# A change to a kernel

A Trainium2 kernel in Tile. Each change is traced through the code before it is run; then its result is given, and at the end why.

## The inputs

From the reference program:

~~~python
D_MODEL = 1024
BATCH = 1
SEQ = 1024
DEPTH = 2
N_MIXERS = 2
N_A_LAYERS = (DEPTH + 1) // 2
N_B_LAYERS = DEPTH // 2
NORM_EPS = 1e-5
D_FF = 4 * D_MODEL
N_MOD = 6
S5_WIDTH = D_MODEL
S5_GROUP = 16
S5_GROUPS = S5_WIDTH // S5_GROUP
S5_STATE = 64
S5_CHUNK = 128
S5_DT_MIN = 0.001
S5_DT_MAX = 0.1
M2_D_INNER = 2 * D_MODEL
M2_HEADDIM = 64
M2_HEADS = M2_D_INNER // M2_HEADDIM
M2_GROUPS = 4
M2_HPG = M2_HEADS // M2_GROUPS
M2_STATE = 128
M2_CONV = 4
M2_CHUNK = 128
M2_CONV_DIM = M2_D_INNER + 2 * M2_GROUPS * M2_STATE
M2_IN_DIM = M2_D_INNER + M2_CONV_DIM + M2_HEADS
M2_DT_MIN = 0.001
M2_DT_MAX = 0.1
kernel_name = 'hybrid_s5_ssd_adaln_trunk'
~~~

The reference program's inputs, by name, type and shape:

~~~text
x: float32 [1, 1024, 1024]
c: float32 [1, 1024]
ada_w: float32 [2, 1024, 6144]
ada_b: float32 [2, 6144]
norm_mix_g: float32 [2, 1024]
norm_mlp_g: float32 [2, 1024]
mlp_w1: float32 [2, 1024, 4096]
mlp_w2: float32 [2, 4096, 1024]
s5_w_in: float32 [1, 1024, 1024]
s5_lambda_re: float32 [1, 64, 64]
s5_lambda_im: float32 [1, 64, 64]
s5_log_dt: float32 [1, 64]
s5_b_re: float32 [1, 64, 64, 16]
s5_b_im: float32 [1, 64, 64, 16]
s5_c_re: float32 [1, 64, 16, 64]
s5_c_im: float32 [1, 64, 16, 64]
s5_d: float32 [1, 1024]
s5_w_glu: float32 [1, 1024, 2048]
s5_b_glu: float32 [1, 2048]
m2_w_in: float32 [1, 1024, 5152]
m2_conv_w: float32 [1, 4, 3072]
m2_conv_b: float32 [1, 3072]
m2_dt_bias: float32 [1, 32]
m2_a_log: float32 [1, 32]
m2_d: float32 [1, 32]
m2_norm_g: float32 [1, 2048]
m2_w_out: float32 [1, 2048, 1024]
final_norm_g: float32 [1024]
~~~

## The kernel

This version passes the check below. Parts that the changes do not touch are left out, as marked.

~~~python
import math
import struct
from contextlib import ExitStack
from types import SimpleNamespace
import concourse.bass as bass
import concourse.tile as tile
from concourse import mybir
from concourse.masks import make_identity
from concourse._compat import with_exitstack
F32 = mybir.dt.float32
F32R = mybir.dt.float32r
I32 = mybir.dt.int32
AF = mybir.ActivationFunctionType
ALU = mybir.AluOpType
PSUM = bass.MemoryType.PSUM
DRAM = bass.MemoryType.DRAM
P = 128
D = 1024
L = 1024
HT = 512
KT = D // P
EARLY = 5
DOWN = "b11", "t3", "t2", "b22", "t1", "t4", "b21"
UPS = 14
EPS = 1e-5
MAGIC = 12582912.0
TWO_PI = 6.283185
C_ADAB = 0
C_GMIX = 96
C_GMLP = 112
C_GFIN = 128
C_BGLU = 136
C_CONVW = 152
C_CONVB = 248
C_D = 272
C_NG = 288
C_N = 304
def bits(v):
    return struct.unpack("I", struct.pack("f", v))[0]
def unbits(v):
    return struct.unpack("f", struct.pack("I", v))[0]
def half_of(half):
    return slice(half * HT, half * HT + HT)
def blk(i, n=P):
    return slice(i * n, i * n + n)
def psum(K):
    K.turn += 1
    i = K.turn % (6 if K.wide else 4)
    if i >= 4:
        return K.pw.tile([P, 512], F32, tag="pw", name="pd")
    return (K.ps if i < 2 or not K.psb else K.psb).tile([P, 512], F32, tag="ps", name="pd")
def psw(K):
    return K.pw.tile([P, 512], F32, tag="pw", name="pm")
def tmp(K, name):
    return K.tmp.tile([P, 512], F32, tag="t", bufs=6, name=name)
def split(K, hi, lo, src):
    K.nc.scalar.copy(hi, src)
    K.nc.vector.tensor_tensor(lo, src, hi.bitcast(F32), op=ALU.subtract)
def unit(K, src, n=1024):
    return unit_of(K, unit_raw(K, src, n), n)
def unit_raw(K, src, n=1024):
    raw = K.raw.tile([P, 1024], F32, tag="raw", name="raw")[:, 0:n]
    K.nc.sync.dma_start(raw, src)
    return raw
def unit_of(K, raw, n=1024):
    K.wturn = (K.wturn + 1) % len(K.wring)
    wt = K.wring[K.wturn]
    hi = wt.tile([P, 1024], F32R, tag="whi", name="whi")[:, 0:n]
    lo = wt.tile([P, 1024], F32R, tag="wlo", name="wlo")[:, 0:n]
    split(K, hi, lo, raw)
    return hi, lo
def unit_ring(K, *pools):
    K.wring, K.wturn = list(pools), -1
def mm3(K, ps, terms, start=True, stop=True, more=False):
    n = len(terms)
    for i, (wh, wl, xh, xl) in enumerate(terms):
        K.nc.tensor.matmul(ps, wh, xh, start=start and i == 0, stop=False, skip_group_check=more)
        K.nc.tensor.matmul(ps, wh, xl, start=False, stop=False, skip_group_check=more)
        K.nc.tensor.matmul(ps, wl, xh, start=False, stop=stop and i == n - 1, skip_group_check=more)
def project(K, u, h, half, p=None, ks=range(KT)):
    p = p or psum(K)
    wh, wl = u
    terms = [(wh[:, blk(k)], wl[:, blk(k)], *h[k][half]) for k in ks]
    mm3(K, p, terms, ks[0] == 0, ks[-1] == KT - 1)
    return p
def rsqrt(K, y, v):
    V = K.nc.vector
    n = v.shape[1]
    i = K.tmp.tile([P, n], I32, tag="rsi", name="rsi")
    t = K.tmp.tile([P, n], F32, tag="rst", name="rst")
# ... lines 91 to 98 left out
def pss(K):
    return K.pss.tile([P, 512], F32, tag="pss", name="pn")
def spread(K, y, bank=pss):
    pb = bank(K)
    for j in range(4):
        K.nc.tensor.matmul(pb[:, blk(j)], y[:, j:j + 1].to_broadcast([P, P]), K.ident, start=True, stop=True)
    return pb
def rstd_half(K, xs, bank=pss, between=lambda: None):
    nc = K.nc
    ss = tmp(K, "ss")
    for k, xa in enumerate(xs):
        if k == 0:
            nc.scalar.activation(ss, xa, AF.Square)
        else:
            sq = tmp(K, "sq")
            nc.scalar.activation(sq, xa, AF.Square)
            nc.vector.tensor_tensor(ss, ss, sq, op=ALU.add)
    pt = pss(K)
    for j in range(4):
        nc.tensor.matmul(pt[:, j:j + 1], ss[:, blk(j)], K.ones, start=True, stop=True)
    v = K.tmp.tile([P, 4], F32, tag="rsv", name="rsv")
    nc.vector.tensor_scalar(v, pt[:, 0:4], 1.0 / D, EPS, op0=ALU.mult, op1=ALU.add)
    y = K.tmp.tile([P, 4], F32, tag="rsy", name="rsy")
    rsqrt(K, y, v)
    between()
    return spread(K, y, bank)
def rstd_first(K, x, load):
    nc = K.nc
    pr = [psw(K), psw(K)]
    for k in range(KT):
        load(k)
        for f in range(2):
            sq = tmp(K, "sq")
            nc.scalar.activation(sq, x[k][f], AF.Square)
            nc.tensor.matmul(pr[f][0:1], K.ones, sq, start=k == 0, stop=k == KT - 1)
    pt = columns(K, pr, 8)
    v = K.tmp.tile([P, 8], F32, tag="rfv", name="rfv")
    nc.vector.tensor_scalar(v, pt[:, 0:8], 1.0 / D, EPS, op0=ALU.mult, op1=ALU.add)
    y = K.tmp.tile([P, 8], F32, tag="rfy", name="rfy")
    rsqrt(K, y, v)
    return [spread(K, y[:, f * 4:f * 4 + 4], psw) for f in range(2)]
def norm_steps(K, x, half, each, bank, order):
    nc = K.nc
    ss = K.br.tile([P, HT], F32, tag="ss", name="ss", bufs=1)
    for n, k in enumerate(order):
        if n == 0:
            nc.scalar.activation(ss, x[k][half], AF.Square)
        else:
            sq = tmp(K, "sq")
            nc.scalar.activation(sq, x[k][half], AF.Square)
            nc.vector.tensor_tensor(ss, ss, sq, op=ALU.add)
        yield
    yield
    pt = bank(K)
    for j in range(4):
        nc.tensor.matmul(pt[:, j:j + 1], ss[:, blk(j)], K.ones, start=True, stop=True)
    v = K.tmp.tile([P, 4], F32, tag="rsv", name="rsv")
    nc.vector.tensor_scalar(v, pt[:, 0:4], 1.0 / D, EPS, op0=ALU.mult, op1=ALU.add)
    y = K.tmp.tile([P, 4], F32, tag="rsy", name="rsy")
    rsqrt(K, y, v)
# ... lines 159 to 164 left out
def norm_tile(K, x, h, pb, G, sh):
    t = tmp(K, "nt")
    K.nc.vector.scalar_tensor_tensor(t, x, G, pb, op0=ALU.mult, op1=ALU.mult)
    shift_split(K, t, h, sh)
def shift_split(K, t, h, sh):
    hi, lo = h
    K.nc.scalar.activation(hi, t, AF.Identity, bias=sh)
    K.nc.vector.scalar_tensor_tensor(lo, t, sh, hi.bitcast(F32), op0=ALU.add, op1=ALU.subtract)
def h_tile(K, k, half, s, dtype=F32R):
    nm = f"h{k}{half}{'hl'[s]}"
    return K.hp.tile([P, HT], dtype, tag=nm, name=nm)
def h_half(K, h, half):
    for k in range(KT):
        h[k][half] = (h_tile(K, k, half, 0), h_tile(K, k, half, 1))
def h_new():
    return [[None, None] for _ in range(KT)]
def x_tiles(pool, order=range(KT)):
    x = h_new()
    for k in order:
        for f in range(2):
            x[k][f] = pool.tile([P, HT], F32, tag=f"x{k}{f}", name=f"x{k}{f}")
    return x
def x_load(K, x, src, ks=range(KT)):
    for k in ks:
        for f in range(2):
            K.nc.sync.dma_start(x[k][f], src[k, :, half_of(f)])
def together(main, other, ratio):
    for _ in main:
        for _ in range(ratio):
            next(other, None)
def drain(gen):
    for _ in gen:
        pass
def mod_rows(K, pool, c):
    nc = K.nc
    t = K.raw.tile([P, 1024], F32, tag="raw", name="craw")
    nc.sync.dma_start(t, c.to_broadcast([P, D]))
    K.cond = pool.tile([P, D], F32, name="cond")
    nc.scalar.activation(K.cond, t, AF.Tanh, scale=0.5)
    nc.vector.scalar_tensor_tensor(K.cond, K.cond, 1.0, t, op0=ALU.add, op1=ALU.mult)
def mod_setup(K):
    nc = K.nc
    cc, tc = K.tmp.tile([P, 8], F32, tag="cc", name="cc"), K.tmp.tile([P, 8], F32, tag="ct", name="ct")
    nc.sync.dma_start(cc, K.io.ccol)
    nc.scalar.activation(tc, cc, AF.Tanh, scale=0.5)
    K.condc = K.const.tile([P, 8], F32, name="condc")
    nc.vector.scalar_tensor_tensor(K.condc, tc, 1.0, cc, op0=ALU.add, op1=ALU.mult)
    K.mod = K.const.tile([P, 96], F32, name="mod")
    K.G = K.const.tile([P, 32], F32, name="G")
def mod_block(K, ada, i, j):
    nc = K.nc
    o = i * 48 + j * 8
    acc = K.tmp.tile([P, 8], F32, tag="macc", name="macc")
    for k in range(8):
        mod_dot(K, ada[i, j * 8 + k], acc[:, k:k + 1])
        if k < 7:
            yield
    m = K.mod[:, o:o + 8]
    nc.vector.scalar_tensor_tensor(
        m, acc, 0.5, K.cst[:, C_ADAB + o:C_ADAB + o + 8], op0=ALU.mult, op1=ALU.add
    )
    if j in (1, 4):
        s = i * 2 + (j == 4)
        g0 = (C_GMLP if j == 4 else C_GMIX) + i * 8
        nc.vector.scalar_tensor_tensor(
            K.G[:, s * 8:s * 8 + 8], m, 1.0, K.cst[:, g0:g0 + 8], op0=ALU.add, op1=ALU.mult
        )
    yield
def mod_dot(K, w, acc):
    pool, bufs = (K.adap, 2) if K.adap else (K.raw, 4)
    r = pool.tile([P, 1024], F32, tag="ada" if K.adap else "raw", name="ada", bufs=bufs)
    K.nc.sync.dma_start(r, w)
    K.nc.vector.scalar_tensor_tensor(r, r, 1.0, K.cond, op0=ALU.mult, op1=ALU.mult, accum_out=acc)
def columns(K, rows, n):
    nc = K.nc
    row = K.wt.tile([P, 1024], F32, tag="whi", name="row")
    for f, r in enumerate(rows):
        nc.scalar.copy(row[0:1, half_of(f)], r[0:1])
    pt = pss(K)
    for j in range(n):
        nc.tensor.matmul(pt[:, j:j + 1], row[0:1, blk(j)], K.ones[0:1], start=True, stop=True)
    return pt
def mod_shift(K, w):
    nc = K.nc
    rows = [psum(K), psum(K)]
    for k in range(KT):
        r = K.raw.tile([P, 1024], F32, tag="raw", name="ada")
        nc.sync.dma_start(r, w[k])
        for f in range(2):
            nc.tensor.matmul(
                rows[f][0:1], K.condc[:, k:k + 1], r[:, half_of(f)], start=k == 0, stop=k == KT - 1
            )
        yield
    pt = columns(K, rows, 8)
    nc.vector.scalar_tensor_tensor(
        K.mod[:, 0:8], pt[:, 0:8], 0.5, K.cst[:, C_ADAB:C_ADAB + 8], op0=ALU.mult, op1=ALU.add
    )
def mod_gate(K, ada, k):
    V = K.nc.vector
    acc = K.tmp.tile([P, 1], F32, tag="mac1", name="mac1")
    mod_dot(K, ada[0, 16 + k], acc)
    m = K.mod[:, 16 + k:17 + k]
    V.scalar_tensor_tensor(m, acc, 0.5, K.cst[:, C_ADAB + 16 + k:C_ADAB + 17 + k], op0=ALU.mult, op1=ALU.add)
    V.tensor_scalar(K.g1h[:, k:k + 1], m, 0.5, None, op0=ALU.mult)
def mods(K, ada, i, js):
    for j in js:
        yield from mod_block(K, ada, i, j)
def modv(K, i, j):
    return K.mod[:, i * 48 + j * 8:i * 48 + j * 8 + 8]
def up_save(K, x, half, save):
    for k in range(KT):
        K.nc.gpsimd.dma_start(save[k, :, half_of(half)], x[k][half])
def up_first(K, x, G, sh, save):
    nc, V = K.nc, K.nc.vector
    h = h_new()
    h_half(K, h, 0)
    up_save(K, x, 0, save)
    pb = rstd_half(K, [x[k][0] for k in range(KT)])
    for k in range(KT):
        t, (hi, lo) = x[k][0], h[k][0]
        V.scalar_tensor_tensor(t, t, G[:, k:k + 1], pb, op0=ALU.mult, op1=ALU.mult)
        nc.scalar.activation(hi, t, AF.Identity, bias=sh[:, k:k + 1])
        V.scalar_tensor_tensor(lo, t, sh[:, k:k + 1], hi.bitcast(F32), op0=ALU.add, op1=ALU.subtract)
    return SimpleNamespace(b11=[h[k][0] for k in range(4)], b21=[h[4 + k][0] for k in range(4)])
def up_second(K, pan, pool, x, G, sh, save):
    nc, V = K.nc, K.nc.vector
    def panel(nm):
        return [
            tuple(pool.tile([P, HT], F32R, tag=f"{nm}{j}{s}", name=f"{nm}{j}{s}") for s in "hl") for j in range(4)
        ]
# ... lines 295 to 298 left out
    dsh = K.tmp.tile([P, 4], F32, tag="dsh", name="dsh")
# ... lines 300 to 303 left out
    for j in range(4):
# ... lines 305 to 309 left out
        V.scalar_tensor_tensor(t2, t22, sh[:, 4 + j:5 + j], t11, op0=ALU.add, op1=ALU.subtract)
        split(K, *pan.t2[j], t2)
        V.scalar_tensor_tensor(t21, t21, sh[:, 4 + j:5 + j], t2, op0=ALU.add, op1=ALU.subtract)
        yield
    for j in range(4):
        t12, t22 = x[j][1], x[4 + j][1]
        V.scalar_tensor_tensor(t12, t22, dsh[:, j:j + 1], t12, op0=ALU.add, op1=ALU.subtract)
        split(K, *pan.t3[j], t12)
        if j % 2:
            yield
    for j in range(4):
        split(K, *pan.t1[j], x[j][0])
    yield
    for j in range(4):
        split(K, *pan.t4[j], x[4 + j][0])
    yield
    for j in range(4):
        shift_split(K, x[4 + j][1], pan.b22[j], sh[:, 4 + j:5 + j])
    yield
    yield
def of_pair(m):
    i = m // 2 * 4 + m % 2
    return i, i + 2
class Up:
    def __init__(self, K, w1, bscr, sscr, cscr):
        self.K, self.w1, self.bscr, self.sscr, self.cscr = K, w1, bscr, sscr, cscr
    def bank(self, m):
        K = self.K
        return (K.ps if m % 4 < 2 else K.psb).tile([P, 512], F32, tag="ps", name="px")
    def second_bank(self):
        return self.K.pw.tile([P, 512], F32, tag="pw", name="pv")
    def product(self, p, u, o, panel, start):
        w = [a[:, o:o + HT] for a in u]
        mm3(self.K, p, [(w[0][:, blk(j)], w[1][:, blk(j)], *panel[j]) for j in range(4)], start, more=True)
    def held(self, p, name, to=None):
        t = tmp(self.K, name)
        if to is None:
            self.K.nc.scalar.copy(t, p)
        else:
            self.K.nc.vector.tensor_tensor(t, to, p, op=ALU.add)
        return t
    def act(self, t, p=None, on_act=False):
        nc = self.K.nc
        if p is not None:
            nc.vector.tensor_tensor(t, t, p, op=ALU.add)
        if on_act:
            nc.scalar.activation(t, t, AF.Relu)
            nc.scalar.activation(t, t, AF.Square)
        else:
            nc.vector.scalar_tensor_tensor(t, t, 0.0, t, op0=ALU.max, op1=ALU.mult)
        return t
    def put(self, nm, m, t):
        self.K.nc.gpsimd.dma_start(self.bscr[DOWN.index(nm)][m // 2][m % 2], t)
    def minus(self, nm, m, a, b, to=None):
        t = to if to is not None else self.K.to.tile([P, HT], F32, tag="tt", name="tt", bufs=4)
        self.K.nc.vector.tensor_tensor(t, a, b, op=ALU.subtract)
        self.put(nm, m, t)
        return t
    def early(self, m, pan):
        nc = self.K.nc
        u0 = unit(self.K, self.w1[of_pair(m)[0]])
        X, Z = self.bank(m), self.second_bank()
        self.product(X, u0, 0, pan.b11, True)
        s1 = self.held(X, "s1")
        nc.gpsimd.dma_start(self.sscr[m], s1)
        self.product(Z, u0, HT, pan.b21, True)
        nc.gpsimd.dma_start(self.cscr[m], self.act(self.held(Z, "s1z", s1), None, True))
    def rows(self, m, pool, late):
        K, V, g = self.K, self.K.nc.vector, SimpleNamespace()
        r0, r1 = [unit_raw(K, self.w1[i]) for i in of_pair(m)]
        g.u0 = unit_of(K, r0) if late else None
        a22 = pool.tile([P, 1024], F32R, tag="br", name="a22", bufs=2)
# ... lines 382 to 390 left out
    def pair(self, m, g, pan, ahead):
        K = self.K
        X = self.bank(m)
        if g.u0:
# ... lines 395 to 397 left out
            Z = self.second_bank()
# ... lines 399 to 405 left out
        W = self.second_bank()
# ... lines 407 to 429 left out
def mlp_down(K, pool, x, bscr, w2, gate, xscr, mid, extra):
    nc, V = K.nc, K.nc.vector
    held = [h_tile(K, p % 8, 0, p // 8, F32) for p in range(16)]
    A11, A12, A21, A22 = range(4)
    def block(s, a, i):
        return w2[s, i, :, a * 256:a * 256 + 256].rearrange("i p c -> p i c")
    def raw_w(q, s):
        if q == 0:
            for j in range(2):
                d = held[2 * s + j].rearrange("p (i c) -> p i c", i=2)
                nc.sync.dma_start(d, block(s, A11, slice(2 * j, 2 * j + 2)))
            return None
        raws = []
        for a in ((A21,), (A22,), (A12,), (A21, A22), (A22,), (A12,))[q - 1]:
            t = K.raw.tile([P, 1024], F32, tag="raw", name="raw")
            nc.sync.dma_start(t.rearrange("p (i c) -> p i c", i=4), block(s, a, slice(0, 4)))
            raws.append(t)
        return raws
    def raw_b(q, s):
        t = (K.wz, pool)[s // 2 % 2].tile([P, 1024], F32, tag="br", name="br", bufs=2)
        t = t.rearrange("p (a t) -> p a t", a=2)
        nc.sync.dma_start(t, bscr[q][s].rearrange("a p t -> p a t"))
        return t
    def split_w(q, s, raw):
        wt = K.wring[(K.wturn + 1) % len(K.wring)]
# ... lines 455 to 459 left out
        K.wturn = (K.wturn + 1) % len(K.wring)
        hi = wt.tile([P, 1024], F32R, tag="whi", name="whi")
        lo = wt.tile([P, 1024], F32R, tag="wlo", name="wlo")
# ... lines 463 to 469 left out
        return hi, lo
    def split_w3(s, raw):
        for j in range(2):
            c = half_of(j)
            V.tensor_tensor(raw[:, c], raw[:, c], held[2 * s + j], op=ALU.subtract)
    def split_b(s, t):
        b = []
        for j in range(2):
            k = (2 * s + j) % 8
            b.append((h_tile(K, k, 1, 0), h_tile(K, k, 1, 1)))
            split(K, *b[j], t[:, j])
        return b
    steps = [(q, s) for q in range(7) for s in range(8)]
    raws, ready = {}, {}
    def load(n):
        if n < len(steps):
            raws[n] = raw_w(*steps[n]), raw_b(*steps[n])
    def prepare(n):
        if n < len(steps):
            q, s = steps[n]
            w, b = raws.pop(n)
            if q == 3:
                split_w3(s, w[0])
            ready[n] = split_w(q, s, w), split_b(s, b)
    def evacuate(q, i, p):
        def add(m, f):
            V.scalar_tensor_tensor(x[m][f], p, gate[:, m:m + 1], x[m][f], op0=ALU.mult, op1=ALU.add)
        a, b = 2 * i, 2 * i + 1
        for m, f in (
            ((a, 1),), ((b, 0), (b, 1)), ((b, 1),), ((a, 0),), ((b, 0), (a, 0)), ((b, 1),), ((a, 1),)
        )[q]:
            add(m, f)
    def banks(q):
        if q in (0, 6):
            return [(K.ps if i < 2 else K.psb).tile([P, HT], F32, tag="ps", name="py") for i in range(4)]
        if q in (1, 3, 5):
            return [psw(K) if i < 3 else pss(K) for i in range(4)]
# ... lines 507 to 511 left out
    X = None
    back = [(k, 1) for k in range(0, KT, 2)] + [(k, f) for k in range(1, KT, 2) for f in range(2)]
    back += [(k, 0) for k in range(0, KT, 2)]
    for n, (q, s) in enumerate(steps):
# ... lines 516 to 522 left out
        if s == 0:
            X = X if q == 4 or q == 2 else banks(q)
            if q == 0:
                first = X
            if q in (2, 4):
                X = first
# ... lines 529 to 538 left out
        if q == 4 and s == 7:
            norms = mid(0, lambda K: K.ps.tile([P, 512], F32, tag="ps", name="pn"), range(KT))
# ... lines 541 to 550 left out
    drain(norms)
def accumulate(K, us, a, f, m, x, gate, to=None):
    p = psum(K)
    wh, wl = us[m // 2]
    o = (m % 2) * 4
    mm3(K, p, [(wh[:, blk(o + k)], wl[:, blk(o + k)], *a[f, k]) for k in range(4)])
    o = (to or x)[m][f]
    K.nc.vector.scalar_tensor_tensor(o, p, gate[:, m:m + 1], x[m][f], op0=ALU.mult, op1=ALU.add)
def exp_acc(K, pool, x, n, minus_one=False):
    V = K.nc.vector
    def T(nm, dt=F32):
        return pool.tile([P, n], dt, tag=f"ea_{nm}{n}", bufs=1, name=f"ea_{nm}")
# ... lines 563 to 586 left out
def sines(K, out, t, turn, bias, u):
    V = K.nc.vector
    V.tensor_scalar(u, t, turn, MAGIC, op0=ALU.add, op1=ALU.add)
    V.scalar_tensor_tensor(u, u, MAGIC, t, op0=ALU.subtract, op1=ALU.subtract)
    K.nc.scalar.activation(out, u, AF.Sin, bias=bias, scale=-TWO_PI)
def s5_tables(K, keep, pool, Lm):
    nc, V, S = K.nc, K.nc.vector, SimpleNamespace()
    def T(nm, n=64):
        return pool.tile([P, n], F32, name=nm, tag=nm, bufs=1)
    def KT_(nm, n=64):
        return keep.tile([P, n], F32, name=nm, tag=nm, bufs=1)
# ... lines 598 to 625 left out
    mag = pool.tile([P, 64, 9], F32, name="mag", tag="mag", bufs=1)
# ... lines 627 to 632 left out
    it = pool.tile([P, 132], I32, name="iti", tag="iti", bufs=1)
# ... lines 634 to 636 left out
    ph = pool.tile([P, 64, 9], F32, name="ph", tag="ph", bufs=1)
# ... lines 638 to 644 left out
    for nm in "12":
        r = keep.tile([P, 64, 9], F32, name="R" + nm, tag="R" + nm, bufs=1)
        u = pool.tile([P, 64, 9], F32, name="su", tag="su", bufs=1)
# ... lines 648 to 654 left out
    s2, nr, ni = T("s2"), T("nr"), T("ni")
    nc.scalar.activation(s2, rt, AF.Sin, scale=TWO_PI / 2)
    nc.scalar.activation(ni, rt, AF.Sin, scale=TWO_PI)
    V.tensor_tensor(s2, s2, s2, op=ALU.mult)
    V.tensor_tensor(s2, s2, m1, op=ALU.mult)
# ... lines 660 to 677 left out
def s5_front(K, S, pool, outp, m):
    nc, V, io = K.nc, K.nc.vector, K.io
    def TT(o, a, b, op):
        V.tensor_tensor(o, a, b, op=op)
    def T(shape, tag, bufs=1):
        return pool.tile(shape, F32, name=tag, tag=tag, bufs=bufs)
    BC = T([P, 4, 8, 16], "BC", 2)
# ... lines 685 to 695 left out
    def cplx(out, X, Y1, Y2, qs):
        sh = [P, 4, 16, 8]
        t = T(sh, "ct")
        out = out[:, qs]
        TT(out, X[:, 0, qs].unsqueeze(3).to_broadcast(sh), Y1[:, qs].unsqueeze(2).to_broadcast(sh), ALU.mult)
        TT(t, X[:, 1, qs].unsqueeze(3).to_broadcast(sh), Y2[:, qs].unsqueeze(2).to_broadcast(sh), ALU.mult)
        TT(out, out, t, ALU.add)
    R1, R2 = [r[:, gs, :] for r in S.R]
    G = SimpleNamespace()
    G.ET = outp.tile([P, 8, 16, 8], F32, name="ET", tag="ET", bufs=2)
    G.Fa = outp.tile([P, 8, 16, 8], F32, name="Fa", tag="Fa", bufs=3)
    F0 = T([P, 8, 16], "F0")
    nc.scalar.copy(F0[0:64], Cs[0:64, 0])
    nc.scalar.copy(F0[64:128], Cs[64:128, 1])
    dI = T([16, 8, 16], "dI")
    TT(
# ... lines 712 to 716 left out
    kp = K.raw.tile([P, 1024], F32, tag="raw", name="kp")[0:16].rearrange("p (t g h) -> p t g h", t=8, g=8)
    for qd in range(2):
        qs = blk(qd, 4)
        cplx(G.ET, bb, R1[:, :, 7::-1], R2[:, :, 7::-1], qs)
        cplx(G.Fa, Cs, R1[:, :, 1:9], R2[:, :, 1:9], qs)
        pk, p0 = pss(K), pss(K)
        for g in range(4):
            gg = qd * 4 + g
            nc.tensor.matmul(p0[0:16, blk(g, 16)], G.ET[:, gg, :, 7], F0[:, gg], start=True, stop=True)
            nc.tensor.matmul(
                pk[0:16, blk(g)], G.ET[:, gg, :, 7], G.Fa[:, gg].rearrange("p h t -> p (h t)"), start=True, stop=True
            )
        TT(kp[:, 0, qs], dI[:, qs], p0[0:16, 0:64].rearrange("p (g h) -> p g h", g=4), ALU.add)
        pk4 = pk[0:16, :].rearrange("p (g h t) -> p t g h", g=4, t=8)
        nc.scalar.copy(kp[:, 1:8, qs, :], pk4[:, 0:7])
    ks = K.kscr[m % 2]
    row = ks[:, :, 0:1024]
    skew = bass.AP(tensor=row.tensor, offset=row.offset, ap=[[8 * 2048, 16], [2048 + 128, 8], [1, 1024]])
    nc.gpsimd.dma_start(skew, kp.rearrange("p t g h -> p (t g h)").unsqueeze(1).to_broadcast([16, 8, 1024]))
    return G
def s5_back(K, S, G, pool, outp, m):
    nc, V = K.nc, K.nc.vector
    def T(shape, tag, bufs=1):
        return pool.tile(shape, F32, name=tag, tag=tag, bufs=bufs)
    def O(shape, tag, bufs=2):
        return outp.tile(shape, F32, name=tag, tag=tag, bufs=bufs)
    M = T([P, 1024], "M")
    nc.gpsimd.dma_start(M, K.kscr[m % 2][:, :, 0:1024].rearrange("h s x -> (h s) x"))
    G.M = O([P, 8, 16, 8], "Mp")
    nc.scalar.copy(G.M, M.rearrange("p (t g h) -> p g h t", t=8, g=8))
    G.Fb = O([P, 8, 16, 8], "Fb")
    nc.gpsimd.dma_start(G.Fb[0:64], G.Fa[64:128])
    nc.gpsimd.dma_start(G.Fb[64:128], G.Fa[0:64])
    G.E = O([P, 8, 192], "E")
    for qd in range(2):
        qs = blk(qd, 4)
        pe = pss(K)
        for g in range(4):
            nc.tensor.transpose(pe[:, blk(g)], G.ET[:, qd * 4 + g].rearrange("p h s -> p (h s)"), K.ident)
        pe3 = pe.rearrange("p (g s) -> p g s", g=4)
        nc.scalar.copy(G.E[:, qs, 0:128], pe3)
        nc.scalar.copy(G.E[:, qs, 128:192], pe3[:, :, 0:64])
    t, u = T([P, 8, 128], "tph"), T([P, 8, 128], "su")
    for g in range(8):
        nc.scalar.activation(t[:, g, :], S.iota[:, 0:128], AF.Identity, scale=S.phi[:, m * 8 + g:m * 8 + g + 1])
    V.tensor_scalar(u, t, MAGIC, None, op0=ALU.add)
    V.scalar_tensor_tensor(u, u, MAGIC, t, op0=ALU.subtract, op1=ALU.subtract)
    nc.scalar.activation(t, u, AF.Abs)
    G.co, G.si = [], []
    for qd in range(2):
        qs = blk(qd, 4)
        co, si = O([P, 4, 128], "co", 3), O([P, 4, 128], "si", 3)
        nc.scalar.activation(si, u[:, qs], AF.Sin, scale=S.nsgn)
        nc.scalar.activation(co, t[:, qs], AF.Sin, scale=-TWO_PI, bias=S.quarter)
        G.co.append(co)
        G.si.append(si)
def s5_uproj(K, h, w):
    nc = K.nc
    ahead = unit(K, w[0])
    for m in range(KT):
        u = ahead
        if m < KT - 1:
            ahead = unit(K, w[m + 1])
        us = K.raw.tile([P, 1024], F32, tag="raw", name="us").rearrange("p (s c) -> p s c", s=8)
        for f in range(2):
            p = project(K, u, h, f)
            nc.scalar.copy(us[:, :, blk(f, 64)], p.rearrange("p (c s) -> p s c", s=8))
            if f == 0:
                yield
        nc.scalar.dma_start(K.uscr[m], us)
        yield
def s5_main(K, S, G, outp, m):
    nc, V = K.nc, K.nc.vector
    def TT(o, a, b, op):
        V.tensor_tensor(o, a, b, op=op)
    def quad(t):
        return t.rearrange("p (g c) -> p g c", g=4)
    U = outp.tile([P, 8, 128], F32, tag="U", name="U", bufs=2)
    nc.sync.dma_start(U, K.uscr[m].rearrange("(g h) s c -> (h s) g c", h=16))
    for qd in range(2):
        g0 = m * 8 + qd * 4
        qs = blk(qd, 4)
        p1, p2 = psw(K), psw(K)
        for g in range(4):
            gg = qd * 4 + g
            nc.tensor.matmul(p1[:, blk(g)], G.E[:, gg, 0:128], U[:, gg, :], start=True, stop=True)
            nc.tensor.matmul(p2[:, blk(g)], G.E[:, gg, 64:192], U[:, gg, :], start=True, stop=True)
        qa, qb = quad(tmp(K, "qa")), quad(tmp(K, "qb"))
        TT(qa, quad(p1), G.co[qd], ALU.mult)
        TT(qb, quad(p2), G.si[qd], ALU.mult)
        TT(qa, qa, qb, ALU.add)
        for g in range(4):
            V.tensor_tensor_scan(
                qb[:, g, :], S.rho[:, g0 + g:g0 + g + 1].to_broadcast([P, 128]), qa[:, g, :], 0.0,
                op0=ALU.mult, op1=ALU.add,
            )
        r1, r2 = qa, qb
        TT(r1, qb, G.co[qd], ALU.mult)
        TT(r2, qb, G.si[qd], ALU.mult)
        py = psw(K)
        for g in range(4):
            gg = qd * 4 + g
            o = py[:, blk(g)]
            later = py[:, g * P + 1:g * P + P]
            nc.tensor.matmul(o, G.M[:, gg].rearrange("p h t -> p (h t)"), U[:, gg, :], start=True, stop=False)
            for F, r in ((G.Fa, r1), (G.Fb, r2)):
                nc.tensor.matmul(
                    later, F[:, gg].rearrange("p h t -> p (h t)"), r[:, g, 0:127], start=False, stop=F is G.Fb
                )
        gy = tmp(K, "gy")
# ... lines 827 to 829 left out
def s5_gather(K, g, m):
    nc, V = K.nc, K.nc.vector
    t = K.raw.tile([P, 1024], F32, tag="raw", name="gfm").rearrange("p (t c) -> p t c", t=8)
    nc.sync.dma_start(t, K.gscr[m].rearrange("g h t c -> (g h) t c"))
    for f in range(2):
        g[m][f] = (h_tile(K, m, f, 0), h_tile(K, m, f, 1))
        hi, lo = [a.rearrange("p (c t) -> p t c", t=8) for a in g[m][f]]
        src = t[:, :, blk(f, 64)]
        nc.scalar.copy(hi, src)
        V.tensor_tensor(lo, src, hi.bitcast(F32), op=ALU.subtract)
def glu_units(K, w, m):
    return [unit(K, w[i]) for i in (m, 8 + m)]
def glu(K, x, src, g, w, us, begun, ada, mid):
    nc, V = K.nc, K.nc.vector
    bg = K.cst[:, C_BGLU:C_BGLU + 16]
    for mg in range(4):
        for i in range(2):
            mod_gate(K, ada, 2 * mg + i)
            x_load(K, x, src, [2 * mg + i])
        for f, i in sorted(((f, i) for i in range(2) for f in range(2)), key=lambda t: t[mg < 3]):
            m = 2 * mg + i
            pv, pg = begun[f] if m == 0 else (None, None)
            ks = range(EARLY if m == 0 else 0, KT)
            pv = project(K, us[2 * i], g, f, pv, ks)
            pg = project(K, us[2 * i + 1], g, f, pg, ks)
            t, y = tmp(K, "gt"), tmp(K, "gv")
            nc.scalar.activation(t, pg, AF.Tanh, bias=K.bgh[:, m:m + 1], scale=0.5)
            V.tensor_scalar(t, t, 1.0, K.g1h[:, m:m + 1], op0=ALU.add, op1=ALU.mult)
            V.scalar_tensor_tensor(y, pv, bg[:, m:m + 1], t, op0=ALU.add, op1=ALU.mult)
            V.tensor_tensor(x[m][f], x[m][f], y, op=ALU.add)
            if mg == 3 and i == 1:
                mid(f)
        if mg == 2:
            K.wturn = -1
        if mg < 3:
            us = glu_units(K, w, 2 * mg + 2) + glu_units(K, w, 2 * mg + 3)
        yield
def ssd_setup(K, keep, pool, h):
    nc, V, S, io = K.nc, K.nc.vector, SimpleNamespace(), K.io
    def TT(o, a, b, op):
        V.tensor_tensor(o, a, b, op=op)
    def T(nm, sh=(P, 256), dt=F32):
        return pool.tile(list(sh), dt, name=nm, tag=nm, bufs=1)
    def KP(nm, sh=(P, 256)):
        return keep.tile(list(sh), F32, name=nm, tag=nm, bufs=1)
# ... lines 875 to 880 left out
    V.memset(ones, 1.0)
    wh, wl = unit(K, io.w_dt, 256)
    al = T("al", (P, 32))
    nc.sync.dma_start(al, io.a_log.to_broadcast([P, 32]))
# ... lines 885 to 887 left out
    for f in range(2):
        p = psum(K)
        mm3(K, p[0:32], [(wh[:, blk(k, 32)], wl[:, blk(k, 32)], *h[k][f]) for k in range(KT)])
        nc.scalar.activation(dtf[:, half_of(f)], p[0:32], AF.Identity, bias=db)
        if f == 0:
            yield
    pt = psum(K)
    for c in range(8):
        nc.tensor.transpose(pt[:, blk(c, 32)], dtf[:, blk(c)], K.ident[0:32, 0:32])
    v, na = T("v"), T("na")
    V.tensor_copy(v, pt[:, 0:256])
    V.tensor_scalar(na, v, -1.0, None, op0=ALU.mult)
    TT(na, na, v, ALU.min)
# ... lines 901 to 934 left out
    rows = T("rows")
# ... lines 936 to 939 left out
def ssd_proj(K, pool, h, g):
    nc, V, io = K.nc, K.nc.vector, K.io
    def start(i):
        cr = pool.tile([P, 3 + L], F32, tag="cr", name="cr", bufs=2)
        acc = pool.tile([P, L], F32, tag="cacc", name="cacc", bufs=2)
        V.memset(cr[:, 0:3], 0.0)
        return i, unit(K, io.w_xbc[i]), cr, acc
    def half(t, f):
        i, u, cr, acc = t
        p = project(K, u, h, f)
        nc.scalar.copy(cr[:, 3 + f * HT:3 + f * HT + HT], p)
        nc.scalar.activation(acc[:, half_of(f)], p, AF.Identity, scale=K.cw[:, i, 3:4], bias=K.cb[:, i:i + 1])
    order = [16 + g, 20 + g] + [g * 4 + j for j in range(4)]
    begun = [start(i) for i in order[0:2]] if g == 0 else []
# ... lines 954 to 984 left out
def ssd_group(K, S, pool, g):
    nc, V = K.nc, K.nc.vector
    dcol = K.cst[:, C_D:C_D + 16]
    def TT(o, a, b, op):
        V.tensor_tensor(o, a, b, op=op)
    def T(nm, sh, bufs=1):
        return pool.tile(sh, F32, name=nm, tag=nm, bufs=bufs)
    prev = None
    for c in range(8):
# ... lines 994 to 1001 left out
        nc.sync.dma_start(xs, K.xscr[gj, :, tk].rearrange("j p t -> p j t"))
        px, pb = psw(K), psw(K)
        for j in range(4):
            nc.tensor.transpose(px[:, blk(j)], xs[:, j, :], K.ident)
        nc.tensor.transpose(pb[:, 0:128], bc[:, 0, :], K.ident)
        nc.tensor.matmul(pb[:, 128:256], bc[:, 0, :], bc[:, 1, :], start=True, stop=True)
        bt, cm = T("bt", [P, P]), T("cm", [P, P])
        nc.scalar.copy(bt, pb[:, 0:128])
        TT(cm, pb[:, 128:256], S.tri, ALU.mult)
        Lm = T("L", [P, 8, P], 2)
        for r in range(8):
            if r < K.nact:
                nc.scalar.activation(Lm[:, r, :], cb[:, r, :], AF.Relu, bias=S.cs[:, c0 + r:c0 + r + 1], scale=-1.0)
            else:
                V.tensor_scalar(Lm[:, r, :], cb[:, r, :], S.ncs[:, c0 + r:c0 + r + 1], 0.0, op0=ALU.add, op1=ALU.min)
        if K.nact:
            nc.scalar.activation(Lm[:, 0:K.nact, :], Lm[:, 0:K.nact, :], AF.Exp, scale=-1.0)
        if K.nact < 8:
            nc.scalar.activation(Lm[:, K.nact:8, :], Lm[:, K.nact:8, :], AF.Exp)
        TT(Lm, Lm, cm.unsqueeze(1).to_broadcast([P, 8, P]), ALU.mult)
        px3 = px.rearrange("p (r q) -> p r q", r=8)
# ... lines 1023 to 1026 left out
        yield
        py = psw(K)
        for r in range(8):
            o = (r % 2) * 64
            nc.tensor.matmul(py[o:o + 64, blk(r // 2)], xdt[:, r, :], Lm[:, r, :], start=True, stop=True)
        y = T("y", [P, 4, P], 1)
        for j in range(4):
# ... lines 1034 to 1036 left out
        if c > 0:
            ec = T("ec", [P, 4, P])
            nc.scalar.activation(ec[0:64], cb[0:64, 0:8:2, :], AF.Exp)
            nc.scalar.activation(ec[64:128], cb[64:128, 1:8:2, :], AF.Exp)
            po = psw(K)
            for j in range(4):
                nc.tensor.matmul(po[:, blk(j)], prev[:, blk(j)], bc[:, 1, :], start=True, stop=True)
            TT(ec, ec, po.rearrange("p (j t) -> p j t", j=4), ALU.mult)
            TT(y, y, ec, ALU.add)
# ... lines 1046 to 1050 left out
        nc.scalar.activation(sq, yz.rearrange("p j t -> p (j t)"), AF.Square)
        pq = psw(K)
        TT(sq[:, 0:256], sq[:, 0:256], sq[:, 256:512], ALU.add)
        TT(sq[:, 0:128], sq[:, 0:128], sq[:, 128:256], ALU.add)
        nc.tensor.matmul(pq[:, 0:1], sq[:, 0:128], K.ones, start=True, stop=True)
        V.tensor_copy(K.ssq[:, g * 8 + c:g * 8 + c + 1], pq[:, 0:1])
        if c < 7:
            pst = psw(K)
            nc.tensor.matmul(pst, bt, dx.rearrange("p r q -> p (r q)"), start=True, stop=True)
            new = T("st", [P, 512], 2)
            if c == 0:
                nc.scalar.copy(new, pst)
            else:
                TT(
                    new.rearrange("p (r q) -> p r q", r=8), prev.rearrange("p (r q) -> p r q", r=8),
# ... lines 1066 to 1070 left out
def ssd_out(K, x, src, gate, x1, mid):
    nc, V = K.nc, K.nc.vector
    ng = K.cst[:, C_NG:C_NG + 16]
    def begin(g):
        if g == 3:
            K.wturn = -1
        us = [unit(K, K.io.w_out[g * 4 + i]) for i in range(4)]
        v = K.tmp.tile([P, 8], F32, tag="ov", name="ov")
        y = K.tmp.tile([P, 8], F32, tag="oy", name="oy")
        V.tensor_scalar(v, K.ssq[:, blk(g, 8)], 1.0 / 512, 4 * EPS, op0=ALU.mult, op1=ALU.add)
        rsqrt(K, y, v)
        return g, us, y, {}
    def rows(t, f):
        g, _, y, _ = t
        pb = spread(K, y[:, f * 4:f * 4 + 4])
        for j in range(4):
            yr = tmp(K, "yr")
            nc.sync.dma_start(yr, K.yscr[g * 4 + j, :, half_of(f)])
            V.scalar_tensor_tensor(yr, yr, ng[:, g * 4 + j:g * 4 + j + 1], pb, op0=ALU.mult, op1=ALU.mult)
            yield j, yr
    def half(t, f, it=None):
        for j, yr in it or rows(t, f):
            t[3][f, j] = (h_tile(K, j, f, 0), h_tile(K, j, f, 1))
            split(K, *t[3][f, j], yr)
    t = begin(0)
    ahead = list(rows(t, 0))
    yield
    half(t, 0, ahead)
    half(t, 1)
    for g in range(4):
        _, us, _, a = t
        for f in range(2):
            for m in range(KT):
                if g == 0 and m == 0:
                    for k in range(KT):
                        nc.sync.dma_start(x[k][f], src[k, :, half_of(f)])
                if m % 2 == 0:
                    yield g, f, m
                accumulate(K, us, a, f, m, x, gate, x1 if g == 3 else None)
            if g == 3:
                mid(f)
            elif f == 0:
                yield g, f, KT
                t = begin(g + 1)
                half(t, 0)
            else:
                half(t, 1)
@with_exitstack
def trunk(ctx: ExitStack, tc: tile.TileContext, io, out):
    nc = tc.nc
    K = SimpleNamespace(nc=nc, tc=tc, io=io, turn=-1, psb=None, wide=False, adap=None, nact=7)
    def perm(name, **kw):
        return ctx.enter_context(tc.tile_pool(name=name, **kw))
    K.const = perm("const", bufs=1)
    K.tmp = perm("tmp", bufs=2)
    K.raw = perm("raw", bufs=4)
    K.wt = perm("wt", bufs=2)
    unit_ring(K, K.wt)
    K.pw = perm("pw", bufs=3, space=PSUM)
    K.hp = perm("hp", bufs=1)
    dr = perm("dr", bufs=1, space=DRAM)
    def scr(name, shape):
        return dr.tile(shape, F32, name=name)
    K.uscr = scr("uscr", [8, P, 8, 128])
    K.kscr = [scr(f"kscr{i}", [16, 8, 2048]) for i in range(2)]
    K.gscr = scr("gscr", [8, 8, 16, 8, 128])
    K.csr = scr("csr", [256, P])
    K.xscr = scr("xscr", [24, P, L])
    K.zscr = scr("zscr", [16, P, L])
    K.yscr = scr("yscr", [16, P, L])
    K.rscr = scr("rscr", [8, P, L])
    K.bscr = [[[scr(f"b{i}{q}{s}", [2, P, HT]) for s in range(8)] for q in range(7)] for i in range(2)]
    K.cscr = scr("cscr", [UPS, P, HT])
    K.sscr = scr("sscr", [UPS, P, HT])
    K.hscr = [scr(f"hscr{i}", [8, P, L]) for i in range(2)]
    def right(name, n=1):
        return tc.alloc_tile_pool(name=name, bufs=n, side="right", reuse_waits="tile")
    def banks(name, n):
        return tc.alloc_tile_pool(name=name, bufs=n, space=PSUM, reuse_waits="tile")
    def left(name, n=1):
        return tc.alloc_tile_pool(name=name, bufs=n, reuse_waits="tile")
    def mlp(i, x, xa, up, pan, gate, mid, cond=None, mods=(), gates=()):
        mods, gates = iter(mods), iter(gates)
        K.wz = right("wz" + str(i), 2)
        unit_ring(K, K.wt, K.wt, K.wy, K.wz, K.wz)
        for t in ("whi", "wlo"):
            K.wz.tile([P, 1024], F32R, tag=t, name=t, bufs=2)
        rows = up.rows(0, K.wz, False)
        K.to = right("to" + str(i))
        for m in range(16):
            ahead = []
            up.pair(m, rows, pan, lambda: m < 15 and ahead.append(up.rows(m + 1, K.wz, m + 1 >= UPS)))
            rows = ahead and ahead[0]
            if m >= 4:
                next(gates, None)
        K.to.release()
        K.tp.release()
        xl = left("xl" + str(i))
        x = x_tiles(xl)
        K.br = right("br" + str(i))
        K.adap = K.br if cond else None
        mlp_down(
            K, K.br, x, K.bscr[i], io.w2[i], gate, K.hscr[i], lambda *a: mid(x, *a), lambda: next(mods, None)
        )
        drain(mods)
        K.adap = None
        K.br.release()
        K.wz.release()
        xl.release()
    K.cst = K.const.tile([P, C_N], F32, name="cst")
    nc.sync.dma_start(K.cst, io.cst)
    mod_setup(K)
    K.ident = K.const.tile([P, P], F32, name="ident")
    make_identity(nc, K.ident)
    K.ones = K.const.tile([P, 1], F32, name="ones")
    nc.vector.memset(K.ones, 1.0)
    K.g1h = K.const.tile([P, 8], F32, name="g1h")
    K.bgh = K.const.tile([P, 8], F32, name="bgh")
    nc.vector.tensor_scalar(K.bgh, K.cst[:, C_BGLU + 8:C_BGLU + 16], 0.5, None, op0=ALU.mult)
    conv = K.const.tile([P, 120], F32, name="conv")
    nc.vector.tensor_scalar(conv, K.cst[:, C_CONVW:C_CONVW + 120], 0.5, None, op0=ALU.mult)
    K.cw = conv[:, 0:96].rearrange("p (i t) -> p i t", t=4)
    K.cb = conv[:, 96:120]
    K.ssq = K.const.tile([P, 32], F32, name="ssq")
    K.wide = False
    K.ps, K.pss = banks("ps", 2), banks("pss5", 3)
    keep5 = tc.alloc_tile_pool(name="keep5", bufs=1, reuse_waits="tile")
    xp = right("x0")
    mod_rows(K, xp, io.c)
    x0 = [xp.tile([P, 1024], F32, tag=f"x0{k}", name=f"x0{k}") for k in range(KT)]
    x = [[t[:, half_of(f)] for f in range(2)] for t in x0]
    t5 = right("tab5")
    Lm = t5.tile([P, 3, 64], F32, name="lam", tag="lam", bufs=1)
    nc.sync.dma_start(Lm, io.lam.rearrange("a p g -> p a g"))
    pb = rstd_first(K, x, lambda k: nc.sync.dma_start(x0[k], io.x[k]))
    shift, scale = mod_shift(K, io.ada0), mod_block(K, io.ada, 0, 1)
    for k in range(KT):
        next(scale)
        if k >= 4:
            next(shift)
    drain(shift)
    h = h_new()
    for f in range(2):
        h_half(K, h, f)
        for k in range(KT):
            nc.vector.scalar_tensor_tensor(x[k][f], x[k][f], K.G[:, k:k + 1], pb[f], op0=ALU.mult, op1=ALU.mult)
        for k in range(KT):
            shift_split(K, x[k][f], h[k][f], K.mod[:, k:k + 1])
    S = s5_tables(K, keep5, t5, Lm)
    t5.release()
    xp.release()
    gen5 = right("gen5")
    main5 = right("main5")
    g = h_new()
    up = s5_uproj(K, h, io.s5_w_in)
    G = {}
    def front(m):
        if m < 8:
            G[m] = s5_front(K, S, gen5, main5, m)
    def back(m):
        if m < 8:
            s5_back(K, S, G[m], gen5, main5, m)
    next(up)
    next(up)
    z = tmp(K, "kz")[:, 0:448]
    nc.vector.memset(z, 0.0)
    for ks in K.kscr:
        before = ks[:, :, 0:896].rearrange("h s (r x) -> (h s) r x", r=2)
        nc.sync.dma_start(before, z.unsqueeze(1).to_broadcast([P, 2, 448]))
    front(0)
    back(0)
    next(up)
    next(up)
    front(1)
    for m in range(8):
        mn = s5_main(K, S, G[m], main5, m)
        next(mn)
        next(up, None)
        drain(mn)
        back(m + 1)
        front(m + 2)
        next(up, None)
        if m == 6:
            us = glu_units(K, io.s5_w_glu, 0)
    K.pss.release()
    K.psb, K.pss = banks("psb", 2), banks("pss", 1)
    for k in range(EARLY):
        s5_gather(K, g, k)
    begun = [[project(K, u, g, f, ks=range(EARLY)) for u in us] for f in range(2)]
    for p in (main5, gen5, keep5):
        p.release()
    K.wy, K.wx = left("wy"), left("wx0", 2)
    unit_ring(K, K.wt, K.wt, K.wx, K.wx, K.wy)
    K.wturn = 1
    us += glu_units(K, io.s5_w_glu, 1)
    for m in range(EARLY, KT):
        s5_gather(K, g, m)
    cond = right("cond")
    mod_rows(K, cond, io.c)
    K.wide = True
    xa = right("xa0")
    x = x_tiles(xa, range(KT - 1, -1, -1))
    mod0 = mods(K, io.ada, 0, (3, 4))
    def entry(i, x, G, sh):
        up = Up(K, io.w1[i], K.bscr[i], K.sscr, K.cscr)
        def mid(f):
            if f == 0:
                up.pan = up_first(K, x, G, sh, K.hscr[i])
            else:
                K.wx.release()
                K.tp = left("tp" + str(i))
                unit_ring(K, K.wt, K.wt, K.wy)
                m = 0
                for _ in up_second(K, up.pan, K.tp, x, G, sh, K.hscr[i]):
                    up.early(m, up.pan)
                    m += 1
                assert m == UPS
        return up, mid
    up, mid = entry(0, x, K.G[:, 8:16], modv(K, 0, 3))
    for _ in glu(K, x, io.x, g, io.s5_w_glu, us, begun, io.ada, mid):
        for _ in range(6):
            next(mod0, None)
    drain(mod0)
    xa.release()
    mod1 = mods(K, io.ada, 1, (0, 1, 2, 3, 4, 5))
    gate0 = mods(K, io.ada, 0, (5,))
    h1 = h_new()
    def mid(x, f, bank, order):
        G, sh = K.G[:, 16:24], modv(K, 1, 0)
        def each(k, pb):
            h1[k][f] = (h_tile(K, k, f, 0), h_tile(K, k, f, 1))
            norm_tile(K, x[k][f], h1[k][f], pb, G[:, k:k + 1], sh[:, k:k + 1])
            nc.gpsimd.dma_start(K.rscr[k, :, half_of(f)], x[k][f])
        return norm_steps(K, x, f, each, bank, order)
    mlp(0, x, xa, up, up.pan, modv(K, 0, 5), mid, True, mod1, gate0)
    cond.release()
    K.wx = left("wx1", 2)
    unit_ring(K, K.wt, K.wt, K.wx, K.wx, K.wy)
    K.wide = False
    h = h1
    keep1 = right("keep1")
    cp = right("conv")
    pr = ssd_proj(K, cp, h, 0)
    t1 = right("tab1")
    setup = ssd_setup(K, keep1, t1, h)
    next(pr)
    next(setup)
    for _ in range(4):
        next(pr)
    S = next(setup)
    for _ in range(8):
        next(pr)
    drain(setup)
    t1.release()
    sp = right("ssd")
    def upto(pr, n):
        for left in pr:
            if left <= n:
                return
    upto(pr, 1)
    group = ssd_group(K, S, sp, 0)
    next(group)
    drain(pr)
    x, x1 = h_new(), h_new()
    h_mix = h
    up, mid = entry(1, x1, K.G[:, 24:32], modv(K, 1, 3))
    outs = ssd_out(K, x, K.rscr, modv(K, 1, 2), x1, mid)
    for gr in range(1, 4):
# ... lines 1339 to 1341 left out
        group = ssd_group(K, S, sp, gr)
        next(group)
        if gr == 3:
            next(outs)
        drain(pr)
    for m in range(KT):
        x[m][:] = [h_tile(K, 4 + m % 4, f, m // 4, F32) for f in range(2)]
# ... lines 1349 to 1359 left out
    K.wide = True
    xa = right("xa1")
    for row, tiles in zip(x1, x_tiles(xa)):
# ... lines 1363 to 1365 left out
    def final(x, f, bank, order):
        def each(k, pb):
            t = tmp(K, "ot")
            gf = K.cst[:, C_GFIN + k:C_GFIN + k + 1]
            nc.vector.scalar_tensor_tensor(t, x[k][f], gf, pb, op0=ALU.mult, op1=ALU.mult)
            nc.sync.dma_start(out[k, :, half_of(f)], t)
        return norm_steps(K, x, f, each, bank, order)
# ... lines 1373 to 1375 left out
def layout(i):
    import numpy as np
    def units(w):
        m = w.shape[1] // P
        return w.reshape(KT, P, m, P).transpose(2, 1, 0, 3).reshape(m, P, 1024)
    def pairs(w):
        n = w.shape[0] // 512
        return w.reshape(n, 4, P, 4, 2, P).transpose(0, 3, 2, 4, 1, 5).reshape(n, 4, P, 1024)
    def cols(v):
        return v.reshape(-1, P).T
    def both(a):
        return np.concatenate([a, a], axis=0)
    def states(re, im):
        o = np.stack([both(re.transpose(1, 0, 2)), both(im.transpose(1, 0, 2))], 1)
        return o.reshape(P, 2, 8, 8, 16).transpose(2, 0, 1, 3, 4)
# ... lines 1391 to 1425 left out
def kernel(**inputs):
# ... lines 1427 to 1431 left out
    io = SimpleNamespace()
    for name, a in arrays.items():
        setattr(io, name, nc.dram_tensor(f"in_{name}", a.shape, mybir.dt.from_np(a.dtype), kind="ExternalInput").ap())
    out = nc.dram_tensor("out", (KT, P, L), F32, kind="ExternalOutput").ap()
# ... lines 1436 to 1440 left out
~~~

## The check

Each version is built for the chip and then run in the instruction-level simulator with its race detector on. The run must end, and the outputs must be finite and agree with the reference within bounds. A version can fail by a data race, a semaphore race, a deadlock, NaN or inf, wrong values, a read of memory that it has not written, or a refusal by the build. The simulator fills memory that was never written with NaN and refuses most reads of bytes that still belong to an earlier tile. Tile gives a tile its slot at its first write; tiles of one tag take their slots in the order in which the code first writes them, while other ready work may be reordered; a deadlock over slots is found when the kernel is built.

## Change 1, to the kernel above

~~~diff
--- before.py
+++ after.py
@@ -231,13 +231,13 @@
         )
     yield
 def mod_dot(K, w, acc):
-    pool, bufs = (K.adap, 2) if K.adap else (K.raw, 4)
+    pool, bufs = (K.adap, K.nada) if K.adap else (K.raw, 4)
     r = pool.tile([P, 1024], F32, tag="ada" if K.adap else "raw", name="ada", bufs=bufs)
     K.nc.sync.dma_start(r, w)
     K.nc.vector.scalar_tensor_tensor(r, r, 1.0, K.cond, op0=ALU.mult, op1=ALU.mult, accum_out=acc)
 def columns(K, rows, n):
     nc = K.nc
-    row = K.wt.tile([P, 1024], F32, tag="whi", name="row")
+    row = K.raw.tile([P, 1024], F32, tag="raw", name="row")
     for f, r in enumerate(rows):
         nc.scalar.copy(row[0:1, half_of(f)], r[0:1])
     pt = pss(K)
@@ -246,9 +246,9 @@
     return pt
 def mod_shift(K, w):
     nc = K.nc
-    rows = [psum(K), psum(K)]
+    rows = [pss(K), pss(K)]
     for k in range(KT):
-        r = K.raw.tile([P, 1024], F32, tag="raw", name="ada")
+        r = K.adap.tile([P, 1024], F32, tag="ada", name="ada", bufs=6)
         nc.sync.dma_start(r, w[k])
         for f in range(2):
             nc.tensor.matmul(
@@ -770,18 +770,34 @@
         nc.scalar.activation(co, t[:, qs], AF.Sin, scale=-TWO_PI, bias=S.quarter)
         G.co.append(co)
         G.si.append(si)
-def s5_uproj(K, h, w):
+def s5_uproj(K, h, w, shift):
     nc = K.nc
-    ahead = unit(K, w[0])
+    cu = K.const.tile([P, 8], F32, name="cu")
+    def column(m, raw):
+        pt = psw(K)
+        for k in range(KT):
+            nc.tensor.matmul(pt[:, 0:1], raw[:, blk(k)], K.mod[:, k:k + 1], start=k == 0, stop=k == KT - 1)
+        nc.vector.tensor_copy(cu[:, m:m + 1], pt[:, 0:1])
+    def out(m, f, us, p):
+        nc.scalar.activation(
+            us[:, :, blk(f, 64)], p.rearrange("p (c s) -> p s c", s=8), AF.Identity, bias=cu[:, m:m + 1]
+        )
+    units = {m: unit(K, w[m]) for m in range(2)}
+    begun = [project(K, units[m], h, 0) for m in range(2)]
+    drain(shift)
+    for m in range(2):
+        column(m, unit_raw(K, w[m]))
+    yield
     for m in range(KT):
-        u = ahead
-        if m < KT - 1:
-            ahead = unit(K, w[m + 1])
         us = K.raw.tile([P, 1024], F32, tag="raw", name="us").rearrange("p (s c) -> p s c", s=8)
         for f in range(2):
-            p = project(K, u, h, f)
-            nc.scalar.copy(us[:, :, blk(f, 64)], p.rearrange("p (c s) -> p s c", s=8))
+            p = begun[m] if m < 2 and f == 0 else project(K, units[m], h, f)
+            out(m, f, us, p)
             if f == 0:
+                if 0 < m < KT - 1:
+                    raw = unit_raw(K, w[m + 1])
+                    column(m + 1, raw)
+                    units[m + 1] = unit_of(K, raw)
                 yield
         nc.scalar.dma_start(K.uscr[m], us)
         yield
@@ -1118,7 +1134,7 @@
 @with_exitstack
 def trunk(ctx: ExitStack, tc: tile.TileContext, io, out):
     nc = tc.nc
-    K = SimpleNamespace(nc=nc, tc=tc, io=io, turn=-1, psb=None, wide=False, adap=None, nact=7)
+    K = SimpleNamespace(nc=nc, tc=tc, io=io, turn=-1, psb=None, wide=False, adap=None, nada=2, nact=7)
     def perm(name, **kw):
         return ctx.enter_context(tc.tile_pool(name=name, **kw))
     K.const = perm("const", bufs=1)
@@ -1202,27 +1218,25 @@
     t5 = right("tab5")
     Lm = t5.tile([P, 3, 64], F32, name="lam", tag="lam", bufs=1)
     nc.sync.dma_start(Lm, io.lam.rearrange("a p g -> p a g"))
+    K.adap, K.nada = right("md"), 6
     pb = rstd_first(K, x, lambda k: nc.sync.dma_start(x0[k], io.x[k]))
-    shift, scale = mod_shift(K, io.ada0), mod_block(K, io.ada, 0, 1)
-    for k in range(KT):
-        next(scale)
-        if k >= 4:
-            next(shift)
-    drain(shift)
+    drain(mod_block(K, io.ada, 0, 1))
     h = h_new()
+    up = s5_uproj(K, h, io.s5_w_in, mod_shift(K, io.ada0))
     for f in range(2):
         h_half(K, h, f)
         for k in range(KT):
             nc.vector.scalar_tensor_tensor(x[k][f], x[k][f], K.G[:, k:k + 1], pb[f], op0=ALU.mult, op1=ALU.mult)
-        for k in range(KT):
-            shift_split(K, x[k][f], h[k][f], K.mod[:, k:k + 1])
+            split(K, *h[k][f], x[k][f])
+        next(up)
     S = s5_tables(K, keep5, t5, Lm)
+    K.adap.release()
+    K.adap, K.nada = None, 2
     t5.release()
     xp.release()
     gen5 = right("gen5")
     main5 = right("main5")
     g = h_new()
-    up = s5_uproj(K, h, io.s5_w_in)
     G = {}
     def front(m):
         if m < 8:
~~~

### Trace

1. Hunks in order:
 - `mod_dot`: `bufs` for tag "ada" becomes `K.nada`.
 - `columns`: `row` moves from `K.wt` "whi" to `K.raw` "raw".
 - `mod_shift`: `rows` move from `psum` to `pss`, and `r` from raw to `K.adap` "ada" with 6 bufs.
 - `s5_uproj`: takes `shift`, adds const tile `cu`, F32 `column` matmuls into `psw` banks, `out` with a bias, two early half-0 projections `begun`, and one more yield.
 - `trunk`: adds `nada=2`, a right pool "md" above "tab5", a drained `mod_block`, `up` created early, `split` instead of `shift_split`, and `next(up)` inside the f loop.

2. Algebra. Before, h = x·G·rstd + sh and u = Wᵀh. Now h = x·G·rstd and u = Wᵀh + Wᵀsh. `units` in `layout` puts block k of unit m as rows k·128.. by columns m·128.., so `raw[:, blk(k)]` is [128 in, 128 out]. Against `K.mod[:, k:k+1]`, eight matmuls give a [128,1] column of Wᵀsh with output channels on partitions, the same partitions as `p`. `bias=cu[:, m:m+1]` is per partition. An ACTIVATE computes func(scale·in + bias), as the Trainium skill's "ScalarE: Activation LUTs" states, so Identity adds it once. The sum is the same up to rounding, and the added term is computed in F32.

3. Does every `cu` column exist before its read? Columns 0 and 1 come from the first `next(up)`. Columns 2..7 come from `if 0 < m < KT - 1` with m = 1..6, writing m+1 = 2..7. `out(0,0)` runs in the second next and `out(2,0)` after column(2). All eight are written under that name first. `units[2..7]` appear in the same places, with 0 and 1 from the dict.

4. Is the shift ready? `drain(shift)` precedes every `column`. Its end writes `K.mod[:, 0:8]` through `columns`. No printed line rewrites columns 0..7 before m = 6; `mod_gate` writes 16.. and comes later.

5. Generator schedule. next 1 (f=0): needs `h[k][0]` only, which was just split; `project(..., 0)` respects that. next 2 (f=1): out(0,0). Then after the pools change: next 3 is (0,f1), whose `h[k][1]` was split at f=1; next 4 is (1,f0). After `back(0)`: next 5 is (1,f1), next 6 is (2,f0). Loop trip m runs (m+2,f1) and (m+3,f0). `s5_main(0)` reads `uscr[0]`, stored in next 3. `s5_main(1)` needs `uscr[1]`, next 5. `s5_main(2)` needs `uscr[2]`, stored in trip 0. `s5_main(7)` needs `uscr[7]`, stored in trip 5. No read precedes its store, and `next(up, None)` absorbs the exhausted end.

6. PSUM "ps" (2 slots, `psb` None). begun[0] and begun[1] take both. Would anything want a third while both are held? `mod_shift` no longer calls `psum`. The next printed call is project(0,f1) in next 3, after out(0,0) freed the first. begun[1] is evacuated in next 4, and project(1,f1) follows it. `s5_tables` lies between and is partly left out; no printed line of it takes a psum bank.

7. PSUM "pss5" (3 slots). The shift holds two rows, and `columns` takes the third while reading them: exactly three. The earlier `pt` of `rstd_first` was read by its `tensor_scalar` already. It fits.

8. PSUM "pw" (3 slots). The order is pr0, pr1, pb0, pb1, col0, col1. In rotation pb1 takes pr0's slot, col0 pr1's, col1 pb0's. pb0's readers are the f=0 scalings, before col1; pb1 stays live until the f=1 scalings, and nothing needs its slot before then. Inside the main loop, do columns collide with live p1, p2, py? Columns are only in f0 parts, called after `drain(mn)`, so the unseen place of the yield in `s5_main` does not matter.

9. Each column's group is start at k=0 and stop at k=7 in its own bank, so no other group's bits there are disturbed. The three rows/pt groups also have separate banks.

10. Tag "whi"/"wlo" in `wt` (2 slots). units 0 and 1 fill them; `row` no longer asks for one, which matters little. units[2] is written in next 4, after units[0]'s last use in next 3. units[3] comes in next 6, after units[1]'s last use in next 5. Trip m creates units[m+4] at (m+3,f0), in the slot of units[m+2], last used in (m+2,f1) just before. No cycle.

11. Tag "raw" (4 slots). us(1) is first written in next 4 and held to next 5; between are raw for m=2 and `kp`. us(0) is held over `s5_tables`, whose printed lines take no raw. In `column(m + 1, raw)` then `unit_of(K, raw)` both readers use one tile, DMA-written once. Slots are ample.

12. `row` in raw: only partition 0 is written and only `row[0:1, ...]` is read by K=1 matmuls, so no unwritten byte is read.

13. "md": 6·4 KiB = 24 KiB. `K.adap` is set before `mod_block` and before `mod_shift` runs in next 1. Both uses name 6 bufs. It is released after `s5_tables`, then set None with `nada` 2, as `mlp` needs. Release order is md, t5, xp, the reverse of allocation. tab5 gains tiles after md is opened; `gen5` does so beneath `main5` in the passing code, so sizes do not depend on being topmost.

14. Space. Right side: x0 holds cond plus eight tiles, 36 KiB, with md 60 KiB, plus tab5. Later `main5` alone holds ET 8, Fa 12, Mp 8, Fb 8, E 12, co 6, si 6, U 8 = 68 KiB, and gen5's printed tiles (BC 4, ct 2, M 4, tph 4, su 4, F0 and dI 1) add 19: 87 KiB over the same left side. So tab5 may reach 27 KiB. Printed big parts are Lm, mag, ph, su, iti, about 8 KiB, plus 256-byte columns. The exact total cannot be formed, since `exp_acc` and `s5_tables` are partly left out, yet the margin is wide.

15. Legality. F32 stationary and F32 moving match. `tensor_copy` and ACTIVATE read PSUM and write SBUF. `split` writes F32R from F32 as elsewhere. No GpSimd touches PSUM.

16. `K.turn` is two lower from here on. The four `begun` of the GLU still take two ps and two psb banks, and m=0 is evacuated before m=1 asks again. No held bank blocks.

17. Weighing: no fault was found. The riskiest new access is begun[1], held in a ps bank across `s5_tables` until next 4; it is closed by `mod_shift` taking `rows = [pss(K), pss(K)]` and by out(0,0) freeing the other bank. A remaining doubt is the unseen size of tab5. The forecast is that the version passes.

Verdict before the run: it passes the check (chance of passing: 87 in 100).

### Result

The version passed the check. It also gave the right result on a Trainium2 chip.

## Why change 1 passed

A near version deadlocked:

~~~text
DeadlockException: Deadlock detected!
Tile dI_999 (needed by I-1000, InstTensorTensor from kernel.py::681) is waiting for a slot of tag 'dI' (without tag= or offset=, a tile's tag is its name) of pool 'gen5' (bufs=1); all of that tag's slots are held by dI_825.
Tile row_516 (needed by I-517, InstTensorCopy from kernel.py::242) is waiting for a slot of tag 'whi' of pool 'wt' (bufs=2); all of that tag's slots are held by whi_422, whi_428.
Tile pd_759 (needed by I-760, InstMatmult from kernel.py::77) is waiting for a slot of tag 'ps' of pool 'ps' (bufs=2); all of that tag's slots are held by pd_432, pd_457.
[cut]
~~~

From that version to this one:

~~~diff
--- before.py
+++ after.py
@@ -238,5 +238,5 @@
 def columns(K, rows, n):
     nc = K.nc
-    row = K.wt.tile([P, 1024], F32, tag="whi", name="row")
+    row = K.raw.tile([P, 1024], F32, tag="raw", name="row")
     for f, r in enumerate(rows):
         nc.scalar.copy(row[0:1, half_of(f)], r[0:1])
~~~

Likely the weakest point is `drain(shift)` inside `s5_uproj`. It runs after `units = {m: unit(K, w[m]) for m in range(2)}` and both `begun` projections, so at that moment both `wt` "whi" slots and both `ps` banks are held. What keeps it right is `row = K.raw.tile([P, 1024], F32, tag="raw", name="row")`: the row draws on a four-slot tag whose earlier tiles are read without the shift.

The near version asks for "whi" there. Its message has `row_516` waiting on `whi_422` and `whi_428`, and `pd_759` waiting on `pd_432` and `pd_457`. Likely `pd_759` is the half-1 projection of unit 0, and the two held banks are `begun`. The ring follows from the code: unit 0's slot frees after that projection. The projection needs a bank that `out(0, 0, ...)` frees. That activation needs `cu`, hence `K.mod`, hence `columns`, hence `row`. The `dI` line is likely a consequence downstream.

The rule, from the code and the message: a tile needed to finish a step must not draw on a slot freed only after that step.

The trace in hindsight. The forecast was right, but the closing step named another resource. Step 6 settles the `ps` half of the ring, and step 10 sees the `whi` half and dismisses it.

Step 10 is false in "`row` no longer asks for one, which matters little": with two "whi" slots and two units held, asking for one is a third claim, and the near version deadlocks on exactly that.

Step 17 credits `rows = [pss(K), pss(K)]` and the freed bank. Both lines also stand in the near version, so they do not suffice; the bank is freed only once `row` has a slot.

Step 14 and part of step 6 rested on left-out lines of `s5_tables`; the pass settles that space and banks suffice. The other recounted slot, yield and KiB figures hold.

To carry over. When a change starts work early and leaves its weight tiles and PSUM banks held until a later value arrives, list every tile that the value's own computation first writes, and check that none shares a tag whose slots are all held by that waiting work.
